# A change to a kernel

A Trainium2 kernel in raw Bass for eight cores. Each change is traced through the code before it is run; then its result is given, and at the end why.

## The inputs

From the reference program:

~~~python
D_MODEL = 1024
BATCH = 1
SEQ = 512
DEPTH = 1
N_META = 16
MLA_HEADS = 8
QK_NOPE_DIM = 128
QK_ROPE_DIM = 64
V_HEAD_DIM = 128
Q_LORA_RANK = 384
KV_LORA_RANK = 256
ROPE_THETA = 10000.0
Q_BLOCK = 128
SOFTMAX_SCALE = (QK_NOPE_DIM + QK_ROPE_DIM) ** -0.5
D_ATTN = MLA_HEADS * V_HEAD_DIM
SSM_HEADS = 16
SSM_HEAD_DIM = 64
SSM_GROUPS = 2
HEADS_PER_GROUP = SSM_HEADS // SSM_GROUPS
SSM_STATE = 128
SSM_CONV = 4
CHUNK = 128
D_SSM = SSM_HEADS * SSM_HEAD_DIM
D_XBC = D_SSM + 2 * SSM_GROUPS * SSM_STATE
D_MIX = D_ATTN + D_SSM
D_FF = 2816
FFN_CONV = 3
EPS = 1e-6
IN_SPLITS = (Q_LORA_RANK, KV_LORA_RANK, QK_ROPE_DIM, D_SSM, D_XBC, SSM_HEADS)
D_IN = sum(IN_SPLITS)
kernel_name = 'hymba_mla_ssd_convffn_layer'
_drawn_inputs = setup_inputs
def setup_inputs(seed: int = 0) -> dict:
    key = jax.random.key(seed)
    ks = jax.random.split(key, 26)
    f32 = jnp.float32
    def nrm(k, shape, scale):
        return scale * jax.random.normal(k, shape, f32)
    def gain(k, n):
        return 1.0 + 0.05 * jax.random.normal(k, (DEPTH, n), f32)
    dt0 = jnp.exp(jax.random.uniform(ks[17], (DEPTH, SSM_HEADS), f32, math.log(1e-3), math.log(1e-1)))
    return {
        'x': nrm(ks[0], (BATCH, SEQ, D_MODEL), 1.0),
        'meta_tokens': nrm(ks[1], (N_META, D_MODEL), 1.0),
        'norm_mix_pre': gain(ks[2], D_MODEL),
        'norm_mix_post': gain(ks[3], D_MODEL),
        'norm_ffn_pre': gain(ks[4], D_MODEL),
        'norm_ffn_post': gain(ks[5], D_MODEL),
        'w_in': nrm(ks[6], (DEPTH, D_MODEL, D_IN), D_MODEL ** -0.5),
        'q_a_norm': gain(ks[7], Q_LORA_RANK),
        'w_uq': nrm(ks[8], (DEPTH, Q_LORA_RANK, MLA_HEADS, QK_NOPE_DIM + QK_ROPE_DIM), Q_LORA_RANK ** -0.5),
        'kv_a_norm': gain(ks[9], KV_LORA_RANK),
        'w_ukv': nrm(ks[10], (DEPTH, KV_LORA_RANK, MLA_HEADS, QK_NOPE_DIM + V_HEAD_DIM), KV_LORA_RANK ** -0.5),
        'attn_out_norm': gain(ks[11], D_ATTN),
        'ssm_conv_w': nrm(ks[12], (DEPTH, SSM_CONV, D_XBC), SSM_CONV ** -0.5),
        'ssm_conv_b': nrm(ks[13], (DEPTH, D_XBC), 0.02),
        'ssm_dt_bias': dt0 + jnp.log(-jnp.expm1(-dt0)),
        'ssm_A_log': jnp.log(jax.random.uniform(ks[14], (DEPTH, SSM_HEADS), f32, 1.0, 16.0)),
        'ssm_D': 1.0 + 0.1 * jax.random.normal(ks[15], (DEPTH, SSM_HEADS), f32),
        'ssm_norm': gain(ks[16], D_SSM),
        'w_out': nrm(ks[18], (DEPTH, D_MIX, D_MODEL), D_MIX ** -0.5),
        'w_up': nrm(ks[19], (DEPTH, D_MODEL, 2 * D_FF), D_MODEL ** -0.5),
        'ffn_conv_w': nrm(ks[20], (DEPTH, FFN_CONV, 2 * D_FF), FFN_CONV ** -0.5),
        'ffn_conv_b': nrm(ks[21], (DEPTH, 2 * D_FF), 0.02),
        'w_down': nrm(ks[22], (DEPTH, D_FF, D_MODEL), D_FF ** -0.5),
    }
def setup_inputs(seed=0):
    import zlib
    import numpy as np
    out = dict(_drawn_inputs(seed))
    spreads = {}
    factors = {'ssm_conv_b': 3.247, 'ffn_conv_b': 3.312}
    for name, (base, spread) in spreads.items():
        noise = np.random.default_rng([zlib.crc32(name.encode()), seed]).standard_normal(out[name].shape)
        drawn = base * np.exp(spread * noise) if base else spread * noise
        out[name] = __import__('jax').numpy.asarray(drawn.astype(out[name].dtype))
    for name, factor in factors.items():
        out[name] = (out[name] * factor).astype(out[name].dtype)
    return out
~~~

## The kernel

This version passes the check below. Parts that the changes do not touch are left out, as marked.

~~~python
from contextlib import ExitStack
import concourse.bass as bass
import numpy as np
from concourse import mybir
F32 = mybir.dt.float32
F32R = mybir.dt.float32r
BF16 = mybir.dt.bfloat16
ALU = mybir.AluOpType
ACT = mybir.ActivationFunctionType
AX = mybir.AxisListType
P = 128
BANK = 512
CORES = 8
D, SEQ, META = 1024, 512, 16
TOK = META + SEQ
OWN = SEQ // CORES
HALO = 2
WIN = OWN + HALO
W0 = TOK - WIN
HALF = TOK // 2
KD = D // P
HEADS, NOPE, ROPE, DV = 8, 128, 64, 128
R_Q, R_KV = 384, 256
KQ, KKV = R_Q // P, R_KV // P
SCALE = float(NOPE + ROPE) ** -0.5
SH, SP, GROUPS, STATE, TAPS = 16, 64, 2, 128, 4
D_SSM = SH * SP
XT = D_SSM // P
# ... lines 29 to 31 left out
PAST = 4
KEYT = PAST + 1
D_FF, FTAPS = 2816, 3
KF = D_FF // P
CF = 2 * KF
UPC = KF // 2
ROWS = HEADS * WIN
RT = 5
RW = 106
CWIN = 70
# ... lines 42 to 51 left out
V_FW = V_CB + CT
V_FB = V_FW + FTAPS * CF
# ... lines 54 to 57 left out
STREAM = (
    [("kd", KD * 80, True), ("kv0", D, True), ("kv1", D, True)]
    + [(f"q{i}", 2 * R_Q, False) for i in range(4)]
# ... lines 61 to 68 stand in the diff
    + [block for c in range(UPC + 1) for block in
       [(f"up{4 * c + i}", D, False) for i in range(4) if c < UPC] + [(f"dn{2 * c - 2 + j}", D, False) for j in range(2) if c]]
)
AT = {name: i for i, (name, _, _) in enumerate(STREAM)}
SPLITS = [name for name, _, split in STREAM if split]
SPLIT_AT = {name: j for j, name in enumerate(SPLITS)}
SLOTS = 10
PARTS = 5
EXTRA = 14
FFN = AT["up0"]
X_PARTS = ((0, 1), (1, 2), (2, 4), (4, 6), (6, 8))
X_PART = [k0 for k0, k1 in X_PARTS for _ in range(k0, k1)]
def slot_at(i):
# ... lines 82 to 85 left out
    turn = (i - FFN - EXTRA) % (SLOTS + EXTRA)
# ... lines 87 to 91 left out
def layer(nc, x_t, x_win, weights, vectors, skip, gains, cos, sin, rope_win, score_mask, y_t):
    with ExitStack() as ctx:
        def sem(name):
            return ctx.enter_context(nc.semaphore(name))
        top = [(nc.sbuf_base + 63) // 64 * 64]
# ... lines 97 to 111 left out
        ones = fixed("ones", [P, P])
        after = fixed("after", [P, P])
        upto = fixed("upto", [WIN, WIN])
# ... lines 115 to 123 left out
        dtm = fixed("dt_past", [P, 2, PAST, SH])
        w_st = fixed("state_weights", [P, PAST, SH])
        acs = fixed("acs", [WIN, 2, SH])
        exp_a = fixed("exp_a", [SH, 1])
        rstd_kv = fixed("rstd_kv", [P, TOK])
        o_x = top[0]
        xhi = fixed("x_hi", [P, KD, TOK], F32R)
        xlo = fixed("x_lo", [P, KD, TOK], F32R)
        o_x_end = top[0]
# ... lines 133 to 139 stand in the diff
        conv = [fixed(f"conv_{i}", [P, TOK]) for i in range(2)]
        tanh_c = fixed("tanh_conv", [P, TOK])
        o_late = top[0]
# ... lines 143 to 145 left out
        o_ctw = top[0]
        ctw = fixed("c_decayed", [P, SH, WIN])
        gpost_rows = fixed("gain_post_rows", [KD, P])
        gpost = fixed("gain_post", [P, KD])
        sums = fixed("square_sums", [P, WIN])
        rstd_w = fixed("rstd_window", [P, 2, WIN])
        rstd_q = fixed("rstd_q", [P, WIN])
        rope_w = fixed("rope_window", [P, WIN])
        ones_r = fixed("ones_rounded", [WIN, P], F32R)
# ... lines 155 to 161 stand in the diff
            assert off * TB + size(shape, dt) <= POOL * TB, name
            return nc.alloc_sbuf_tensor_at(name, shape, dt, offset=pool0 + int(off * TB))
        top[0] += POOL * TB
# ... lines 165 to 167 left out
        kvr = at("kv_raw", [P, KKV, TOK], 0)
        kvsq = at("kv_square", [P, KKV, TOK], 2)
# ... lines 170 to 177 left out
        o_lat = at("o_lat", [P, KKV, ROWS], 23)
# ... lines 179 to 184 left out
        kv_t = at("kv_t", [P, KKV, TOK], 12)
        kv_tok = at("kv_tok", [P, KEYT, R_KV], 14)
# ... lines 187 to 194 left out
        yg = at("y_gated", [P, XT, WIN], 2)
        ssm_t = at("ssm_t", [P, XT, WIN], 4)
        mix_n = at("mix_n", [P, KD, WIN], 1)
        x2g = at("x2_by_gain", [P, KD, WIN], 2)
        gain_b = at("gain_last", [P, D], 5)
# ... lines 200 to 205 stand in the diff
            t = nc.alloc_sbuf_tensor_at(name, shape, dt, offset=off[0])
            off[0] += (size(shape, dt) + 63) // 64 * 64
# ... lines 208 to 213 left out
        h1_own = late("h1_own", [OWN, D])
# ... lines 215 to 226 left out
        probs_lo_end = nc.alloc_sbuf_tensor_at("probs_lo_end", [TOK - PAST * P, ROWS], F32R,
                                               offset=o_late + 4 * KEYT * R_KV)
        assert 4 * (KEYT * R_KV + ROWS) <= 2 * 4 * D
        wlo = [nc.alloc_sbuf_tensor_at(f"weights_lo_{i}", [P, D], F32R, offset=o) for i, o in enumerate(slots)]
        ps = ctx.enter_context(nc.psum_tensor("ps", [P, 8, BANK], F32))
# ... lines 232 to 244 left out
        s_evac = sem("tile_copied")
        s_dtx, s_dtl, s_dt, s_dtt, s_smt = (
            sem(n) for n in ("dt_biased", "dt_log", "dt_ready", "dt_turned", "dt_cols"))
        s_dtm, s_suf, s_wexp, s_wst = sem("dt_masked"), sem("decay_sums"), sem("decay_exps"), sem("state_weights")
        s_kswap, s_kpe = sem("k_pe_swapped"), sem("k_pe_ready")
        s_decm = sem("decays_times_cb")
        s_kvsq, s_kvss, s_rkv, s_kvt, s_kvturn, s_kvtok = (
            sem(n) for n in ("kv_squared", "kv_sums", "rstd_kv", "kv_t_ready", "kv_turned", "kv_tok_ready"))
        s_kpesw, s_kpe2, s_dahi = sem("k_pe_turned_halves"), sem("k_pe_both"), sem("dt_a_hi")
# ... lines 254 to 257 left out
        s_kvhi, s_kvlo, s_kthi, s_ktlo = sem("kv_hi"), sem("kv_lo"), sem("kv_tok_hi"), sem("kv_tok_lo")
        s_plo = sem("probs_lo")
        s_S, s_max, s_exp, s_P, s_T, s_pt = (
            sem(n) for n in ("scores_ready", "max_ready", "exps_ready", "probs_ready", "probs_turned", "probs_t"))
        s_ztanh, s_zs = sem("z_tanh"), sem("z_silu")
        s_ol, s_olc = sem("o_lat_done"), sem("o_lat_copied")
        s_xg, s_gpost = sem("x_window_normed"), sem("gain_post")
        s_osq, s_ocopy, s_osum, s_oss, s_rat, s_at = (
            sem(n) for n in ("o_squared", "o_copied", "o_squares_added", "o_square_sums", "rstd_attn", "attn_t"))
        s_conv, s_tanh, s_silu = sem("conv_done"), sem("conv_tanh"), sem("silu_ready")
# ... lines 268 to 271 left out
        s_amov, s_acsb, s_ctwe, s_ctw, s_seg, s_dect, s_decx, s_dec2, s_skipd, s_cb, s_M = (
            sem(n) for n in ("acs_moving", "acs_broadcast", "acs_exps", "c_decayed", "segments", "segments_subtracted",
# ... lines 274 to 288 left out
        def used(name):
            return s_used, AT[name] + 1
# ... lines 291 to 294 left out
        def pair(b, r=P, w=HALF):
            return ps[0:r, 2 * b:2 * b + 2, 0:w]
# ... lines 297 to 303 left out
        TILES = [("kd", 80, 0), ("kv0", P, 2), ("kv1", P, 4), ("B0", P, 0), ("B1", P, 6)] + \
                [(f"xs{m}", P, 2 - 2 * (m % 2)) for m in range(XT)]
        TILE = {name: n for n, (name, _, _) in enumerate(TILES)}
        BANK_OF = {name: b for name, _, b in TILES}
        CONVS = ["B0", "B1", "C0", "C1"] + [f"xs{m}" for m in range(XT)]
        CONV_CH = {"B0": XT, "B1": XT + 1, "C0": XT + 2, "C1": XT + 3} | {f"xs{m}": m for m in range(XT)}
        ST_SSQ, ST_RQ, ST_NM, ST_DEN, ST_RDEN, ST_LAST, ST_EPS = 0, 2, 4, 10, 16, 42, 60
        eps = stat[:, ST_EPS:ST_EPS + 1]
# ... lines 312 to 364 left out
            def step(ins):
                ins.then_inc(s_pool, 1)
                n[0] += 1
# ... lines 368 to 398 left out
        def _(act):
            sc = nc.scalar
            n = [0]
            def step(ins):
                ins.then_inc(s_act, 1)
                n[0] += 1
# ... lines 405 to 407 left out
            def upper_upto(last):
                while made[0] <= last:
                    j = made[0]
                    made[0] += 1
                    w = STREAM[AT[SPLITS[j]]][1]
                    act.wait_ge(*landed(SPLITS[j]))
                    if before(part_at, j):
                        act.wait_ge(s_used, AT[SPLITS[before(part_at, j)[-1]]] + 1)
                    sc.activation(whi[part_at(j)][:, 0:w], block_of(SPLITS[j]), ACT.Copy).then_inc(s_hi, 1)
# ... lines 417 to 424 left out
            def rstd_of_parts(dst, last, bias, bias_ready, squared, signal):
# ... lines 426 to 429 left out
                sc.activation(dst, dst, ACT.Exp, scale=-0.5).then_inc(signal, 1)
# ... lines 431 to 447 left out
            sc.activation(ones_r[:, :], ones[0:WIN, :], ACT.Copy).then_inc(s_xw, 1)
            sc.activation(xw[:, :, :], x32[:, :, W0:TOK], ACT.Copy).then_inc(s_xw, 1)
# ... lines 450 to 458 left out
            sc.activation(dt_b[:, :], dt_b[:, :], ACT.Ln, bias=1.0).then_inc(s_dtl, 1)
            for j in range(KKV):
                act.wait_ge(s_evac, TILE[f"kv{j}"] + 1)
# ... lines 462 to 466 left out
            sc.activation(smt[0:WIN, PAST, :], ps[0:WIN, 7, PAST * 48:KEYT * 48], ACT.Copy).then_inc(s_smt, 1)
            sc.activation(gpost[:, :], ps[:, 7, KEYT * 48:KEYT * 48 + KD], ACT.Copy).then_inc(s_gpost, 1)
# ... lines 469 to 471 left out
            sc.activation(two(kpe_t[ROPE:P, :]), ps[ROPE:P, 2:4, 0:HALF], ACT.Copy, scale=-1.0).then_inc(s_kpe2, 1)
# ... lines 473 to 475 left out
            sc.activation(w_st[:, :, :], ps[:, 7, 0:PAST * SH].rearrange("p (t h) -> p t h", h=SH), ACT.Exp)\
                .then_inc(s_wexp, 1)
            step(sc.activation(acs[:, 0, :], ps[0:WIN, 7, PAST * SH:KEYT * SH], ACT.Copy))
            sc.activation(acs[:, 1, :], ps[0:WIN, 7, PAST * SH:KEYT * SH], ACT.Exp).then_inc(s_wexp, 1)
            act.wait_ge(s_kvt, KKV)
            act.wait_ge(s_kpe, 1)
            act.wait_ge(s_ropew, 1)
            sc.activation(kv_hi[:, :, :], kv_t[:, :, :], ACT.Copy).then_inc(s_kvhi, 1)
# ... lines 484 to 490 stand in the diff
            act.wait_ge(*used("uk1"))
            for ct in range(KKV):
                sc.activation(two(qlat_hi[:, ct, :]), pair(2 + ct), ACT.Copy).then_inc(s_qlhi, 1)
            upper_upto(SPLIT_AT["B1"])
            def tanh_of(name, w=TOK):
                i = CONVS.index(name)
                act.wait_ge(s_conv, i + 1)
                if i:
                    act.wait_ge(s_silu, i)
                sc.activation(tanh_c[:, 0:w], conv[i % 2][:, 0:w], ACT.Tanh).then_inc(s_tanh, 1)
            def decays(half):
                act.wait_ge(s_dect, half + 1)
                h = slice(HG * half, HG * (half + 1))
                sc.activation(dec[:, h, :], dec[:, h, :], ACT.Exp).then_inc(s_decx, 1)
                act.wait_ge(s_acsb, half + 1)
                sc.activation(ctw[:, h, :].rearrange("p (b h) l -> p b (h l)", b=2), ps[:, 6:8, 0:4 * WIN], ACT.Exp)\
                    .then_inc(s_ctwe, 1)
            def turned(r):
# ... lines 509 to 512 left out
                sc.activation(probs_t[0:TOK - PAST * P, PAST, RW * r:RW * r + w], ps[0:TOK - PAST * P, 5, 0:w],
                              ACT.Copy).then_inc(s_pt, 1)
            for r in range(RT + 1):
                if r < RT:
# ... lines 517 to 520 left out
                    sc.activation(two(probs[r % 2][0:w, :]), pair((r + 1) % 2, w), ACT.Exp, scale=SCALE,
                                  bias=col(ST_NM + r, w), accum_out=col(ST_DEN + r, w)).then_inc(s_exp, 1)
                if r:
                    turned(r - 1)
                if r == 0:
                    tanh_of("B0")
                if r == 2:
                    tanh_of("B1")
                    act.wait_ge(s_kvtok, 1)
# ... lines 530 to 554 stand in the diff
            sc.activation(rstd_w[:, 0, :], rstd_w[:, 0, :], ACT.Exp, scale=-0.5).then_inc(s_rat, 1)
            sc.preload_act_table(ACT.Tanh)
            def xs_copies(m):
                act.wait_ge(s_xturn, m + 1)
                sc.activation(xs_tok[:, m * P:(m + 1) * P], ps[0:WIN, 5, 0:P], ACT.Copy).then_inc(s_xw_tok, 1)
            def state_copy(d):
                act.wait_ge(s_st, d + 1)
                sc.activation(state[:, 2 * d * P:2 * (d + 1) * P], ps[:, 6, 0:2 * P], ACT.Copy).then_inc(s_stc, 1)
            def square_y(g):
                act.wait_ge(s_yg, g + 1)
                t = slice(4 * g, 4 * g + 4)
                sc.activation(sq[1][:, t, :], yg[:, t, :], ACT.Square).then_inc(s_ysq, 1)
# ... lines 567 to 572 stand in the diff
                    sc.activation(b_tok[:, :, 0:STATE], ps[:, 4, :].rearrange("p (t c) -> p t c", c=P), ACT.Copy)\
                        .then_inc(s_btok, 1)
                    act.wait_ge(s_bturn, 2)
                    sc.activation(b_tok[:, :, STATE:], ps[:, 5, :].rearrange("p (t c) -> p t c", c=P), ACT.Copy)\
                        .then_inc(s_btok, 1)
                if 1 <= m <= XT:
# ... lines 579 to 585 left out
            for g in range(GROUPS):
# ... lines 587 to 589 left out
                sc.activation(rstd_w[:, g, :], rstd_w[:, g, :], ACT.Exp, scale=-0.5).then_inc(s_ry, 1)
            act.wait_ge(*used(f"out{2 * KD - 1}"))
# ... lines 592 to 598 left out
            sc.activation(sums[:, :], sums[:, :], ACT.Exp, scale=-0.5).then_inc(s_rpost, 1)
# ... lines 600 to 606 left out
            sc.activation(rstd_w[:, 0, :], rstd_w[:, 0, :], ACT.Exp, scale=-0.5).then_inc(s_rff, 1)
            sc.preload_act_table(ACT.Tanh)
            def value_tap(b):
                act.wait_ge(*used(f"up{4 * b + 3}"))
                if b >= 2:
                    act.wait_ge(s_actf, b - 1)
                w, bias = V_FW + 2 * CF + KF + 2 * b, V_FB + KF + 2 * b
                sc.activation(cv[b % 2][:, 2, :], ps[:, 2 + b % 2, 2:2 + OWN], ACT.Identity, scale=vec[:, w:w + 1],
                              bias=vec[:, bias:bias + 1]).then_inc(s_vtap, 1)
            for b in range(UPC):
# ... lines 617 to 622 left out
                sc.activation(th[b % 2][:, :, :], cv[b % 2][:, 0:2, :], ACT.Tanh).then_inc(s_fth, 1)
            sc.preload_act_table_set("natural_log_exp_and_others")
            done()
            act.wait_ge(*used(f"dn{KF - 1}"))
# ... lines 627 to 634 left out
        def _(dve):
            ve = nc.vector
            n = [0]
            def step(ins):
                ins.then_inc(s_dve, 1)
                n[0] += 1
# ... lines 641 to 643 left out
            def lower_upto(last):
                while made[0] <= last:
                    j = made[0]
                    made[0] += 1
                    w = STREAM[AT[SPLITS[j]]][1]
                    dve.wait_ge(s_hi, j + 1)
                    ve.tensor_tensor(lower_of(SPLITS[j]), block_of(SPLITS[j]),
                                     whi[part_at(j)][:, 0:w].bitcast(F32), ALU.subtract).then_inc(s_lo, 1)
# ... lines 652 to 656 left out
            def over_l(ap):
                return ap.unsqueeze(2).broadcast_to([WIN, SH, WIN])
            def over_h(ap):
                return ap.unsqueeze(1).broadcast_to([WIN, SH, WIN])
# ... lines 661 to 680 left out
            dve.wait_ge(*used("kd"))
            step(ve.tensor_tensor(two(dt_a[:, :]), ps[ROPE:80, 0:2, 0:HALF], two(rstd_b[ROPE:80, :]), ALU.mult))
            dve.wait_ge(s_xw, 2)
            ve.tensor_tensor(two(kraw[:, :]), pair(0, ROPE), two(rstd_b[0:ROPE, :]), ALU.mult).then_inc(s_evac, 1)
            done()
            ve.tensor_scalar(dt_a[:, :], dt_a[:, :], vec[0:SH, V_DTB:V_DTB + 1], None, ALU.add).then_inc(s_dtx, 1)
            ve.tensor_tensor(xg[:, :, :], xg[:, :, :], rstd_b[:, TOK - CWIN:TOK].unsqueeze(1).broadcast_to([P, KD, CWIN]),
                             ALU.mult).then_inc(s_xg, 1)
            dve.wait_ge(*used("kv0"))
            ve.tensor_tensor(two(kvr[:, 0, :]), pair(1), two(rstd_b[:, :]), ALU.mult).then_inc(s_evac, 1)
# ... lines 691 to 696 left out
            ve.tensor_scalar(sm[32:32 + SH, :], sm[0:SH, :], exp_a[:, 0:1], -1.0, ALU.mult, ALU.mult).then_inc(s_dt, 1)
            dve.wait_ge(s_tab, 16 * 6)
            step(ve.tensor_tensor(kpe_t[0:ROPE, :], kraw[:, :], cos_t[:, :], ALU.mult))
            dve.wait_ge(*used("kv1"))
            ve.tensor_tensor(two(kvr[:, 1, :]), pair(2), two(rstd_b[:, :]), ALU.mult).then_inc(s_evac, 1)
# ... lines 702 to 704 left out
            ve.tensor_tensor(kpe_t[0:ROPE, :], kpe_t[0:ROPE, :], ktmp[:, :], ALU.add).then_inc(s_kpe, 1)
            dve.wait_ge(*used("q3"))
# ... lines 707 to 712 left out
            ve.tensor_copy(da_hi[:, :], smt[0:WIN, PAST, 32:48]).then_inc(s_dahi, 1)
            dve.wait_ge(s_dahi, 1)
            ve.tensor_tensor(da_lo[:, :], smt[0:WIN, PAST, 32:48], da_hi[:, :].bitcast(F32), ALU.subtract).then_inc(s_dahi, 1)
# ... lines 716 to 726 left out
            dve.wait_ge(*used("uq1"))
# ... lines 728 to 731 left out
            for b in range(2):
                dve.wait_ge(*used(f"uq{2 * b + 2}"))
                ve.tensor_tensor(qnope[:, b * HALF:(b + 1) * HALF].rearrange("p (h q) -> p h q", q=WIN),
                                 ps[:, 2 + b, 0:HALF].rearrange("p (h q) -> p h q", q=WIN),
                                 over_heads(rstd_q[:, :], P, HEADS // 2), ALU.mult).then_inc(s_qnope, 1)
            lower_upto(SPLIT_AT["B0"])
            dve.wait_ge(s_kvhi, 1)
            dve.wait_ge(s_kvturn, 1)
            ve.tensor_tensor(kv_lo[:, :, :], kv_t[:, :, :], kv_hi[:, :, :].bitcast(F32), ALU.subtract).then_inc(s_kvlo, 1)
            for ct in range(KKV):
                dve.wait_ge(s_qlhi, ct + 1)
# ... lines 743 to 751 stand in the diff
                i, b = CONVS.index(name), CONVS.index(name) % 2
                c = CONV_CH[name]
                window = name[0] == "C"
                if i >= 2:
                    dve.wait_ge(s_conv, i - 1)
                if window:
                    dve.wait_ge(*used("C1"))
                    w, src = WIN, ps[:, 6, int(name[1]) * CWIN + CWIN - WIN - TAPS + 1:(int(name[1]) + 1) * CWIN]
                else:
                    dve.wait_ge(*used(name))
                    w, src = TOK, xpad[b]
                    bank = BANK_OF[name]
                    ve.tensor_tensor(two(xpad[b][:, TAPS - 1:TAPS - 1 + TOK]), ps[:, bank:bank + 2, 0:HALF], two(rstd_b[:, :]),
                                     ALU.mult).then_inc(s_evac, 1)
                    if name in ("xs0", "xs1"):
                        step(ve.memset(xpad[b][:, 0:TAPS - 1], 0.0))
                        done()
                    dve.wait_ge(s_evac, TILE[name] + 1)
                if i >= 2:
                    dve.wait_ge(s_silu, i - 1)
                if i - 2 >= CONVS.index("xs0"):
                    dve.wait_ge(s_xturn, i - 2 - CONVS.index("xs0") + 1)
                cvt = conv[b][:, 0:w]
                def tap(t):
                    return vech[:, t * CT + c:t * CT + c + 1]
                step(ve.tensor_scalar(cvt, src[:, TAPS - 1:TAPS - 1 + w], tap(TAPS - 1), tap(TAPS),
                                      ALU.mult, ALU.add))
                for t in range(TAPS - 1):
                    done()
                    ins = ve.scalar_tensor_tensor(cvt, src[:, t:t + w], tap(t), cvt, ALU.mult, ALU.add)
                    if t < TAPS - 2:
                        step(ins)
                    else:
                        ins.then_inc(s_conv, 1)
            def silu(name):
                i = CONVS.index(name)
                w = WIN if name[0] == "C" else TOK
                dst = {"B": b_t, "C": c_t}[name[0]][:, int(name[1]), :] if name[0] in "BC" else conv[i % 2][:, :]
                dve.wait_ge(s_tanh, i + 1)
                ve.scalar_tensor_tensor(dst, tanh_c[:, 0:w], 1.0, conv[i % 2][:, 0:w], ALU.add, ALU.mult)\
                    .then_inc(s_silu, 1)
            def segments(half):
                h = slice(HG * half, HG * (half + 1))
                dve.wait_ge(s_seg, half + 1)
                dve.wait_ge(s_wexp, 2)
                ve.tensor_tensor(dec[:, h, :].rearrange("p (b h) l -> p b h l", b=2),
                                 ps[0:WIN, 6:8, 0:4 * WIN].rearrange("p b (h l) -> p b h l", l=WIN),
                                 acs[:, 0, h].rearrange("p (b h) -> p b h", b=2).unsqueeze(3)
                                 .broadcast_to([WIN, 2, 4, WIN]), ALU.subtract).then_inc(s_dect, 1)
            def decayed(g):
                h = slice(HG * g, HG * (g + 1))
                dve.wait_ge(s_ctwe, g + 1)
                dve.wait_ge(s_silu, CONVS.index("C1") + 1)
                ve.tensor_tensor(ctw[:, h, :], ctw[:, h, :], over_heads(c_t[:, g, :], P, HG), ALU.mult).then_inc(s_ctw, 1)
                dve.wait_ge(s_decx, g + 1)
                ve.tensor_tensor(dec[:, h, :], dec[:, h, :], smt[0:WIN, PAST, h].unsqueeze(2).broadcast_to([WIN, HG, WIN]),
                                 ALU.mult).then_inc(s_dec2, 1)
            def probs_lower(r):
# ... lines 810 to 812 left out
                ve.tensor_tensor(probs_lo[:, :, q], ps[:, 4, 0:PAST * w].rearrange("p (t q) -> p t q", q=w),
                                 probs_t[:, 0:PAST, q].bitcast(F32), ALU.subtract).then_inc(s_plo, 1)
                ve.tensor_tensor(probs_lo_end[:, q], ps[0:k, 5, 0:w], probs_t[0:k, PAST, q].bitcast(F32), ALU.subtract)\
                    .then_inc(s_plo, 1)
            convolve("B0")
            for r in range(RT):
                w = rows(r)
                dve.wait_ge(s_S, r + 1)
# ... lines 821 to 828 stand in the diff
                ve.tensor_scalar(probs[r % 2][0:w, :], probs[r % 2][0:w, :], col(ST_RDEN + r, w), None, ALU.mult)\
                    .then_inc(s_P, 1)
                if r:
                    probs_lower(r - 1)
                if r == 0:
                    silu("B0")
                if r == 1:
# ... lines 836 to 846 stand in the diff
                                     ALU.subtract).then_inc(s_ktlo, 1)
# ... lines 848 to 869 stand in the diff
                t = slice(4 * g, 4 * g + 4)
                dve.wait_ge(s_yps, g + 1)
                dve.wait_ge(s_zs, 1)
                ve.scalar_tensor_tensor(yg[:, t, :].rearrange("p t q -> p (t q)"), zs[:, t, :].rearrange("p t q -> p (t q)"),
# ... lines 874 to 880 left out
                                 ps[:, 4, :].rearrange("p (t h e) -> p t h e", h=2, e=SP), w, ALU.mult)\
                    .then_inc(s_xdte, 1)
# ... lines 883 to 890 stand in the diff
                        ve.tensor_tensor(attn_t[:, :, :], attn_t[:, :, :], over_tiles(rstd_w[:, 0, :], HEADS), ALU.mult)\
                            .then_inc(s_at, 1)
# ... lines 893 to 899 stand in the diff
                                     dec[:, :, :].rearrange("p (g h) l -> p g h l", g=GROUPS),
                                     ps[0:WIN, 7, 0:GROUPS * WIN].rearrange("p (g l) -> p g l", l=WIN).unsqueeze(2)
                                     .broadcast_to([WIN, GROUPS, HG, WIN]), ALU.mult).then_inc(s_decm, 1)
                if m == 2:
                    ve.tensor_tensor(skip_d[:, :, :], over_h(ident[0:WIN, 0:WIN]), over_l(skip_b[:, :]), ALU.mult)\
                        .then_inc(s_skipd, 1)
                if m == 4:
                    dve.wait_ge(s_skipd, 1)
                    dve.wait_ge(s_decm, 1)
                    ve.tensor_tensor(dec[:, :, :], dec[:, :, :], skip_d[:, :, :], ALU.add).then_inc(s_M, 1)
# ... lines 910 to 918 left out
            for g in range(GROUPS):
# ... lines 920 to 922 left out
                ve.tensor_tensor(ssm_t[:, t, :], yg[:, t, :], over_tiles(rstd_w[:, g, :], 4), ALU.mult).then_inc(s_ssm, 1)
# ... lines 924 to 931 left out
            for half in range(2):
# ... lines 933 to 935 left out
                ve.tensor_tensor(h1[:, t, :], mix_n[:, t, :], xw[:, t, :], ALU.add).then_inc(s_h1, 1)
# ... lines 937 to 941 left out
            for i in range(4):
                t = slice(2 * i, 2 * i + 2)
                ve.tensor_tensor(x2t[:, t, :], x2g[:, t, :], over_tiles(rstd_w[:, 0, :], 2), ALU.mult).then_inc(s_x2, 1)
            def ffn_chunk(b):
                dve.wait_ge(*used(f"up{4 * b + 3}"))
                if b >= 2:
                    dve.wait_ge(s_actf, b - 1)
                src, dst = (ps[:, 6 + b % 2, :], ps[:, 2 + b % 2, :]), cv[b % 2]
                for t in (2, 1, 0):
                    for i in (0, 1, 3) if t == 2 else range(4):
                        j = 2 * b + i % 2
                        if i < 2:
                            w, bias = vecf[:, t, j:j + 1], vecf[:, FTAPS, j:j + 1]
                        else:
                            w = vec[:, V_FW + t * CF + KF + j:V_FW + t * CF + KF + j + 1]
                            bias = vec[:, V_FB + KF + j:V_FB + KF + j + 1]
# ... lines 958 to 970 left out
            def gate(b):
                dst, out = cv[b % 2], act[:, 2 * b:2 * b + 2, :]
# ... lines 973 to 995 left out
        def _(pe):
            mm = nc.tensor.matmul
# ... lines 998 to 1001 left out
            def turn(out_ap, in_ap, k):
                return nc.tensor.transpose(out_ap, in_ap, ident[0:k, 0:k])
# ... lines 1004 to 1054 left out
            pe.wait_ge(s_evac, TILE["kv0"] + 1)
# ... lines 1056 to 1070 left out
            turn(ps[:, 7, KEYT * 48:KEYT * 48 + KD], gpost_rows[:, :], KD).then_inc(s_dtt, 1)
            pe.wait_ge(s_kvsq, KKV)
# ... lines 1073 to 1094 left out
            for i in range(5):
                pe.wait_ge(*landed(f"uq{i}"))
                for c in range(min(2, 9 - chunk)):
                    part, k = chunk // KQ, chunk % KQ
                    w = block_of(f"uq{i}")[:, c * BANK:(c + 1) * BANK]
                    if part == 0:
                        for h in range(HEADS):
                            for half in range(2):
                                ins = mm(ps[half * H:(half + 1) * H, 4 + h // 4, h % 4 * WIN:(h % 4 + 1) * WIN],
# ... lines 1104 to 1108 left out
                    if chunk == KQ:
                        dt_sums()
                        pe.wait_ge(s_kpe2, 1)
# ... lines 1112 to 1128 stand in the diff
                    h = 4 * i + hh
                    for ct in range(KKV):
                        for half in range(2):
                            w0 = hh * R_KV + ct * P + half * H
                            ins = mm(ps[half * H:(half + 1) * H, 4 + 2 * ct + i, hh * WIN:(hh + 1) * WIN],
# ... lines 1134 to 1153 left out
            def z_cols(k):
                pe.wait_ge(*landed(f"z{k}"))
                by_channels(6, block_of(f"z{k}"), xg[:, k, xwin], k == 0, k == KD - 1).then_inc(s_used, 1)
            def masked_segments(half):
                for b in range(2):
                    h = HG * half + 4 * b
                    mm(ps[0:WIN, 6 + b, 0:4 * WIN], ones_r[:, 0:WIN], acs_hi[:, h:h + 4, :], start=True, stop=False)
                    mm(ps[0:WIN, 6 + b, 0:4 * WIN], ones_r[:, 0:WIN], acs_lo[:, h:h + 4, :], start=False, stop=False)
                    ins = mm(ps[0:WIN, 6 + b, 0:4 * WIN], ident_bf[0:WIN, 0:WIN],
                             later_bf[:, :].unsqueeze(1).broadcast_to([WIN, 4, WIN]), start=False, stop=True)
                ins.then_inc(s_seg, 1)
            def sums_to_all(half):
                for b in range(2):
                    h = HG * half + 4 * b
                    mm(ps[:, 6 + b, 0:4 * WIN], ones_r[:, :], acs_hi[:, h:h + 4, :], start=True, stop=False)
                    ins = mm(ps[:, 6 + b, 0:4 * WIN], ones_r[:, :], acs_lo[:, h:h + 4, :], start=False, stop=True)
                ins.then_inc(s_acsb, 1)
            def state_c():
                for i in range(2):
                    pe.wait_ge(*landed(f"C{i}"))
                    for kk in range(4):
                        k = 4 * i + kk
                        ins = by_channels(6, block_of(f"C{i}")[:, kk * GROUPS * STATE:(kk + 1) * GROUPS * STATE], xg[:, k, :],
                                          k == 0, k == KD - 1, GROUPS)
                    ins.then_inc(s_used, 1)
            def turn_when_ready(r):
                pe.wait_ge(s_P, r + 1)
                if r:
                    pe.wait_ge(s_plo, 2 * r)
                turn_probs(r)
            tile("B0")
            pe.wait_ge(s_kvlo, 1)
            pe.wait_ge(s_qllo, KKV)
            scores(0)
            tile("B1")
# ... lines 1189 to 1234 stand in the diff
                w = block_of(f"uv{i}")
                for hh in range(4):
                    h = 4 * i + hh
                    for ct in range(KKV):
                        o = (hh * KKV + ct) * DV
                        for half in range(2):
                            ins = mm(ps[half * H:(half + 1) * H, 4 + i, hh * WIN:(hh + 1) * WIN], w[:, o + half * H:o + half * H + H],
# ... lines 1242 to 1247 stand in the diff
                    pe.wait_ge(s_xdte, m)
                    pe.wait_ge(s_xw_tok, m)
                else:
                    pe.wait_ge(s_btok, GROUPS)
                x = conv[CONVS.index(f"xs{m}") % 2]
                for t in range(PAST):
                    turn(ps[:, 4, t * P:(t + 1) * P], x[:, t * P:(t + 1) * P], P)
                turn(ps[0:WIN, 5, 0:P], x[:, win], P).then_inc(s_xturn, 1)
# ... lines 1256 to 1266 left out
            def y_cols(g):
                pe.wait_ge(s_stc, (g + 1) * (XT // 2 // GROUPS))
                pe.wait_ge(s_M, 1)
                pe.wait_ge(s_ctw, GROUPS)
                pe.wait_ge(s_xw_tok, (g + 1) * (XT // GROUPS))
# ... lines 1272 to 1281 left out
            def y_sums(g):
                pe.wait_ge(s_ysq, g + 1)
                for t in range(4):
                    ins = mm(ps[:, g, 0:WIN], ones[:, :], sq[1][:, 4 * g + t, :], start=t == 0, stop=t == 3)
                ins.then_inc(s_yss, 1)
            for m in range(XT):
                if m < 2:
                    pe.wait_ge(s_olc, 2 * KKV)
                else:
# ... lines 1291 to 1311 stand in the diff
                    y_cols(0)
            pe.wait_ge(s_at, 1)
            pe.wait_ge(s_evac, TILE["xs6"] + 1)
            for k in range(3):
                out_cols(k, attn_t[:, k, :])
            turn_values(XT - 1)
# ... lines 1318 to 1322 left out
            pe.wait_ge(s_evac, TILE["xs7"] + 1)
# ... lines 1324 to 1383 left out
def weight_blocks(w_in, w_uq, w_ukv, w_out, w_up, w_down):
# ... lines 1385 to 1392 left out
    state_c = k_tiles(wxbc[:, (XT + GROUPS) * P:])
# ... lines 1394 to 1436 left out
    for core in range(CORES):
# ... lines 1438 to 1464 left out
~~~

## The check

Each version is built for the chip and then run in the instruction-level simulator with its race detector on. The run must end, and the outputs must be finite and agree with the reference within bounds. A version can fail by a data race, a semaphore race, a deadlock, NaN or inf, wrong values, a read of memory that it has not written, or a refusal by the build. The simulator fills memory that was never written with NaN and refuses most reads of bytes that still belong to an earlier tile.

## Change 1, to the kernel above

~~~diff
--- before.py
+++ after.py
@@ -61,8 +61,8 @@
     + [(f"uq{i}", min(2, 9 - 2 * i) * BANK, False) for i in range(5)]
     + [(f"uk{i}", 4 * R_KV, False) for i in range(2)]
     + [("B0", D, True), ("B1", D, True)]
+    + [(f"z{k}", D, False) for k in range(KD)]
     + [("C0", D, False), ("C1", D, False)]
-    + [(f"z{k}", D, False) for k in range(KD)]
     + [(f"uv{i}", 4 * KKV * DV, False) for i in range(2)]
     + [(f"xs{m}", D, True) for m in range(XT)]
     + [(f"out{k}", D, False) for k in range(2 * KD)]
@@ -133,7 +133,6 @@
         whi = [fixed(f"weights_hi_{i}", [P, D], F32R) for i in range(PARTS)]
         b_t = fixed("b_t", [P, GROUPS, TOK])
         c_t = fixed("c_t", [P, GROUPS, WIN])
-        o_b_tok = top[0]
         b_tok = fixed("b_tok", [P, PAST, GROUPS * STATE])
         zs = fixed("z_silu", [P, XT, WIN])
         xpad = [fixed(f"xpad_{i}", [P, TAPS - 1 + TOK + 1]) for i in range(2)]
@@ -155,7 +154,6 @@
         da_hi = fixed("dt_a_hi", [WIN, SH], F32R)
         da_lo = fixed("dt_a_lo", [WIN, SH], F32R)
         acs_hi = nc.alloc_sbuf_tensor_at("acs_moving_hi", [WIN, SH, WIN], F32R, offset=o_ctw)
-        acs_lo = nc.alloc_sbuf_tensor_at("acs_moving_lo", [WIN, SH, WIN], F32R, offset=o_b_tok)
         pool0 = top[0]
         POOL = 28
         def at(name, shape, off, dt=F32):
@@ -200,6 +198,7 @@
         dec = at("decay", [WIN, SH, WIN], 26)
         skip_d = at("skip_diagonal", [WIN, SH, WIN], 7)
         xs_tok = at("xs_tok", [WIN, D_SSM], 18)
+        acs_lo = at("acs_moving_lo", [WIN, SH, WIN], 20, F32R)
         state = at("state", [P, D_SSM], 20)
         off = [o_x]
         def late(name, shape, dt=F32):
@@ -484,7 +483,7 @@
             act.wait_ge(s_kvturn, 1)
             for b in range(2):
                 step(sc.activation(kv_tok[:, 2 * b:2 * b + 2, :], ps[:, b, :].rearrange("p (t c) -> p t c", c=R_KV), ACT.Copy))
-            sc.activation(kv_tok[0:TOK - PAST * P, 4, :], ps[0:TOK - PAST * P, 6, 0:R_KV], ACT.Copy)\
+            sc.activation(kv_tok[0:TOK - PAST * P, 4, :], ps[0:TOK - PAST * P, 7, 0:R_KV], ACT.Copy)\
                 .then_inc(s_kvtok, 1)
             upper_upto(SPLIT_AT["B0"])
             sc.preload_act_table(ACT.Tanh)
@@ -530,25 +529,24 @@
                     sc.activation(kv_tok_hi[:, 0:PAST, :], kv_tok[:, 0:PAST, :], ACT.Copy).then_inc(s_kthi, 1)
                     sc.activation(kv_tok_hi[0:TOK - PAST * P, PAST, :], kv_tok[0:TOK - PAST * P, PAST, :], ACT.Copy)\
                         .then_inc(s_kthi, 1)
-                if r == 3:
-                    tanh_of("C0", WIN)
-                    tanh_of("C1", WIN)
-                    decays(0)
                 if r == 4:
-                    decays(1)
-            upper_upto(SPLIT_AT["xs0"])
-            act.wait_ge(*used("z7"))
-            sc.activation(zs[:, :, :].rearrange("p (a t) q -> p a (t q)", a=2), pair(3), ACT.Tanh, scale=0.5).then_inc(s_ztanh, 1)
+                    act.wait_ge(*used("z7"))
+                    sc.activation(zs[:, :, :].rearrange("p (a t) q -> p a (t q)", a=2), pair(3), ACT.Tanh, scale=0.5)\
+                        .then_inc(s_ztanh, 1)
+                    upper_upto(SPLIT_AT["xs0"])
+            tanh_of("C0", WIN)
+            tanh_of("C1", WIN)
+            sc.preload_act_table_set("natural_log_exp_and_others")
             upper_upto(SPLIT_AT["xs1"])
-            sc.preload_act_table_set("natural_log_exp_and_others")
-            for ct in range(KKV):
-                for h in range(2):
-                    act.wait_ge(s_ol, 2 * ct + h + 1)
-                    sc.activation(o_lat[:, ct, h * HALF:(h + 1) * HALF], ps[:, 2 * ct + h, 0:HALF], ACT.Copy)\
+            for h in range(2):
+                for ct in range(KKV):
+                    act.wait_ge(s_ol, 2 * h + ct + 1)
+                    sc.activation(o_lat[:, ct, h * HALF:(h + 1) * HALF], ps[:, 2 * h + ct, 0:HALF], ACT.Copy)\
                         .then_inc(s_olc, 1)
             act.wait_ge(*used("uv1"))
             sc.activation(sq[0][:, :, :].rearrange("p (a h) q -> p a (h q)", a=2), pair(2), ACT.Square).then_inc(s_osq, 1)
             upper_upto(SPLIT_AT["xs3"])
+            decays(0)
             act.wait_ge(s_oss, 1)
             step(sc.activation(rstd_w[:, 0, :], ps[:, 6, 0:WIN], ACT.Ln, scale=1.0 / D, bias=eps))
             done()
@@ -567,6 +565,8 @@
             for m in range(XT + 2):
                 if m < XT:
                     upper_upto(SPLIT_AT["xs0"] + min(XT - 1, m + 3))
+                    if m == 2:
+                        decays(1)
                     tanh_of(f"xs{m}")
                 if m == 0:
                     act.wait_ge(s_bturn, 1)
@@ -743,9 +743,6 @@
                 ve.tensor_tensor(two(qlat_lo[:, ct, :]), pair(2 + ct), two(qlat_hi[:, ct, :].bitcast(F32)), ALU.subtract)\
                     .then_inc(s_qllo, 1)
             lower_upto(SPLIT_AT["B1"])
-            dve.wait_ge(s_dahi, 2)
-            for dst, src in ((acs_hi, da_hi), (acs_lo, da_lo)):
-                ve.tensor_tensor(dst[:, :, :], over_h(upto[:, :]), over_l(src[:, :].bitcast(F32)), ALU.mult).then_inc(s_amov, 1)
             dve.wait_ge(s_wexp, 1)
             ve.tensor_tensor(w_st[:, :, :], w_st[:, :, :], dtm[:, 0, :, :], ALU.mult).then_inc(s_wst, 1)
             def convolve(name):
@@ -821,8 +818,6 @@
                 step(ve.tensor_reduce(col(ST_NM + r, w), pair((r + 1) % 2, w), AX.XY, ALU.max))
                 done()
                 ve.tensor_scalar(col(ST_NM + r, w), col(ST_NM + r, w), -SCALE, None, ALU.mult).then_inc(s_max, 1)
-                if r >= 3:
-                    segments(r - 3)
                 dve.wait_ge(s_exp, r + 1)
                 step(ve.reciprocal(col(ST_RDEN + r, w), col(ST_DEN + r, w)))
                 done()
@@ -836,11 +831,7 @@
                     convolve("B1")
                 if r == 2:
                     silu("B1")
-                    convolve("C0")
-                    convolve("C1")
                 if r == 3:
-                    silu("C0")
-                    silu("C1")
                     dve.wait_ge(s_kthi, 2)
                     k = TOK - PAST * P
                     ve.tensor_tensor(kv_tok_lo[:, 0:PAST, :], kv_tok[:, 0:PAST, :], kv_tok_hi[:, 0:PAST, :].bitcast(F32),
@@ -848,22 +839,27 @@
                     ve.tensor_tensor(kv_tok_lo[0:k, PAST, :], kv_tok[0:k, PAST, :], kv_tok_hi[0:k, PAST, :].bitcast(F32),
                                      ALU.subtract).then_inc(s_ktlo, 1)
                 if r == 4:
-                    decayed(0)
+                    dve.wait_ge(s_ztanh, 1)
+                    ve.scalar_tensor_tensor(zs[:, :, :].rearrange("p (a t) q -> p a (t q)", a=2),
+                                            zs[:, :, :].rearrange("p (a t) q -> p a (t q)", a=2), 1.0, pair(3),
+                                            ALU.add, ALU.mult).then_inc(s_zs, 1)
+                    dve.wait_ge(s_dahi, 2)
+                    for dst, src in ((acs_hi, da_hi), (acs_lo, da_lo)):
+                        ve.tensor_tensor(dst[:, :, :], over_h(upto[:, :]), over_l(src[:, :].bitcast(F32)), ALU.mult)                            .then_inc(s_amov, 1)
+                    lower_upto(SPLIT_AT["xs0"])
             probs_lower(RT - 1)
-            decayed(1)
-            lower_upto(SPLIT_AT["xs0"])
-            dve.wait_ge(s_ztanh, 1)
-            ve.scalar_tensor_tensor(zs[:, :, :].rearrange("p (a t) q -> p a (t q)", a=2),
-                                    zs[:, :, :].rearrange("p (a t) q -> p a (t q)", a=2), 1.0, pair(3),
-                                    ALU.add, ALU.mult).then_inc(s_zs, 1)
-            lower_upto(SPLIT_AT["xs1"])
+            convolve("C0")
+            convolve("C1")
+            silu("C0")
+            silu("C1")
+            segments(0)
             dve.wait_ge(s_osq, 1)
             ve.tensor_tensor(attn_t[:, :, :].rearrange("p (a h) q -> p a h q", a=2),
                              pair(2).rearrange("p a (h q) -> p a h q", q=WIN),
                              vec[:, V_ATT:V_ATT + HEADS].rearrange("p (a h) -> p a h", a=2).unsqueeze(3)
                              .broadcast_to([P, 2, HEADS // 2, WIN]), ALU.mult).then_inc(s_ocopy, 1)
             ve.tensor_reduce(sums[:, :], sq[0][:, :, :].rearrange("p h q -> p q h"), AX.X, ALU.add).then_inc(s_osum, 1)
-            lower_upto(SPLIT_AT["xs3"])
+            lower_upto(SPLIT_AT["xs1"])
             def over_tiles(ap, n):
                 return ap.unsqueeze(1).broadcast_to([P, n, WIN])
             def gate_y(g):
@@ -883,8 +879,8 @@
             dve.wait_ge(s_wst, 1)
             for m in range(XT + 1):
                 if m < XT:
-                    lower_upto(SPLIT_AT["xs0"] + min(XT - 1, m + 3))
                     convolve(f"xs{m}")
+                    lower_upto(SPLIT_AT["xs0"] + min(XT - 1, m + 2))
                     if m == 1:
                         dve.wait_ge(s_rat, 1)
                         dve.wait_ge(s_ocopy, 1)
@@ -893,7 +889,12 @@
                     silu(f"xs{m}")
                 if m:
                     weigh(m - 1)
+                if m == 0:
+                    decayed(0)
+                if m == 1:
+                    segments(1)
                 if m == 3:
+                    decayed(1)
                     dve.wait_ge(s_cb, 1)
                     dve.wait_ge(s_dec2, GROUPS)
                     ve.tensor_tensor(dec[:, :, :].rearrange("p (g h) l -> p g h l", g=GROUPS),
@@ -1112,17 +1113,18 @@
                 ins.then_inc(s_used, 1)
             pe.wait_ge(s_kvt, KKV)
             pe.wait_ge(s_rq, 1)
+            pe.wait_ge(s_wexp, 2)
             for t in range(KEYT):
                 w = key_rows(t)
                 for j in range(KKV):
                     c = (t % 2) * R_KV + j * P
-                    ins = turn(ps[0:w, t // 2 if t < PAST else 6, c:c + P], kv_t[:, j, t * P:t * P + w], P)
+                    ins = turn(ps[0:w, t // 2 if t < PAST else 7, c:c + P], kv_t[:, j, t * P:t * P + w], P)
             ins.then_inc(s_kvturn, 1)
             pe.wait_ge(s_qpe, 1)
-            pe.wait_ge(s_kvtok, 1)
-            pe.wait_ge(s_wexp, 2)
             for i in range(2):
                 pe.wait_ge(s_qnope, i + 1)
+                if i:
+                    pe.wait_ge(s_kvtok, 1)
                 pe.wait_ge(*landed(f"uk{i}"))
                 w = block_of(f"uk{i}")
                 for hh in range(4):
@@ -1189,46 +1191,43 @@
             pe.wait_ge(s_evac, TILE["B0"] + 1)
             scores(1)
             turn_when_ready(0)
+            pe.wait_ge(s_evac, TILE["B1"] + 1)
+            for k in range(3):
+                z_cols(k)
             pe.wait_ge(s_exp, 1)
             scores(2)
             turn_when_ready(1)
-            pe.wait_ge(s_evac, TILE["B1"] + 1)
-            state_c()
+            for k in range(3, 6):
+                z_cols(k)
             pe.wait_ge(s_exp, 2)
             scores(3)
             turn_when_ready(2)
-            pe.wait_ge(s_conv, CONVS.index("C1") + 1)
-            pe.wait_ge(s_amov, 2)
-            masked_segments(0)
+            for k in range(6, KD):
+                z_cols(k)
             pe.wait_ge(s_exp, 3)
             scores(4)
-            pe.wait_ge(s_dect, 1)
-            sums_to_all(0)
             turn_when_ready(3)
-            pe.wait_ge(s_ctwe, 1)
-            masked_segments(1)
-            pe.wait_ge(s_dect, 2)
-            sums_to_all(1)
-            pe.wait_ge(s_ctwe, 2)
-            for k in range(4):
-                z_cols(k)
-            turn_when_ready(4)
-            for k in range(4, KD):
-                z_cols(k)
-            pe.wait_ge(s_plo, 2 * RT)
-            pe.wait_ge(s_ktlo, 2)
-            pe.wait_ge(s_exp, RT)
-            for ct in range(KKV):
-                for h in range(2):
+            def latent_out(h):
+                for ct in range(KKV):
                     for t in range(KEYT):
                         k = key_rows(t)
-                        out = ps[:, 2 * ct + h, 0:HALF]
+                        out = ps[:, 2 * h + ct, 0:HALF]
                         c, q = slice(ct * P, (ct + 1) * P), slice(h * HALF, (h + 1) * HALF)
                         lower = probs_lo[:, t, q] if t < PAST else probs_lo_end[:, q]
                         mm(out, kv_tok_hi[0:k, t, c], probs_t[0:k, t, q], start=t == 0, stop=False)
                         mm(out, kv_tok_hi[0:k, t, c], lower, start=False, stop=False)
                         ins = mm(out, kv_tok_lo[0:k, t, c], probs_t[0:k, t, q], start=False, stop=t == KEYT - 1)
                     ins.then_inc(s_ol, 1)
+            pe.wait_ge(s_exp, 4)
+            pe.wait_ge(s_plo, 2 * 3)
+            pe.wait_ge(s_ktlo, 2)
+            latent_out(0)
+            turn_when_ready(4)
+            pe.wait_ge(s_zs, 1)
+            state_c()
+            pe.wait_ge(s_exp, RT)
+            pe.wait_ge(s_plo, 2 * RT)
+            latent_out(1)
             for i in range(2):
                 pe.wait_ge(s_olc, 2 * KKV - 1 + i)
                 pe.wait_ge(*landed(f"uv{i}"))
@@ -1242,6 +1241,9 @@
                                      o_lat[:, ct, h * WIN:(h + 1) * WIN], start=ct == 0 and hh == 0,
                                      stop=ct == KKV - 1 and hh == 3)
                 ins.then_inc(s_used, 1)
+            pe.wait_ge(s_conv, CONVS.index("C1") + 1)
+            pe.wait_ge(s_amov, 2)
+            masked_segments(0)
             def turn_values(m):
                 pe.wait_ge(s_silu, CONVS.index(f"xs{m}") + 1)
                 if m:
@@ -1291,21 +1293,30 @@
                     pe.wait_ge(s_evac, TILE[f"xs{m}"] - 1)
                 tile(f"xs{m}")
                 if m == 0:
-                    pe.wait_ge(s_osum, 1)
-                    pe.wait_ge(s_zs, 1)
-                    mm(ps[:, 6, 0:WIN], ones[:, :], sums[:, :], start=True, stop=True).then_inc(s_oss, 1)
+                    pe.wait_ge(s_dect, 1)
+                    sums_to_all(0)
                     pe.wait_ge(s_ocopy, 1)
                     for g in range(GROUPS):
                         for t in range(PAST):
                             ins = turn(ps[:, 4 + g, t * P:(t + 1) * P], b_t[:, g, t * P:(t + 1) * P], P)
                         ins.then_inc(s_bturn, 1)
+                    pe.wait_ge(s_osum, 1)
+                    pe.wait_ge(s_ctwe, 1)
+                    mm(ps[:, 6, 0:WIN], ones[:, :], sums[:, :], start=True, stop=True).then_inc(s_oss, 1)
+                if m == 1:
+                    pe.wait_ge(s_ctwe, 1)
+                    pe.wait_ge(s_rat, 1)
+                    masked_segments(1)
                 if m == 2:
-                    pe.wait_ge(s_zs, 1)
+                    pe.wait_ge(s_dect, 2)
+                    sums_to_all(1)
+                if m:
+                    turn_values(m - 1)
+                if m == 2:
+                    pe.wait_ge(s_ctwe, 2)
                     for g in range(GROUPS):
                         ins = mm(ps[0:WIN, 7, g * WIN:(g + 1) * WIN], b_t[:, g, win], c_t[:, g, :], start=True, stop=True)
                     ins.then_inc(s_cb, 1)
-                if m:
-                    turn_values(m - 1)
                 if m >= 3 and m % 2:
                     past_state((m - 3) // 2)
                 if m == XT - 1:
~~~

### Trace

1. Hunks in order.
- STREAM: z0..z7 move before C0, C1.
- `acs_lo` leaves `o_b_tok` for pool offset 20, where `state` also starts.
- ACT `kv_tok` tail reads bank 7, not 6.
- ACT: z tanh moves into r == 4; C tanhs follow the loop; `o_lat` copies run h outer; `decays(0)` follows xs3, `decays(1)` is at m == 2.
- DVE: `acs_hi/lo` products and z gating move to r == 4; C convolutions, silus and `segments(0)` follow the loop; lowers shift; `decayed(0)`, `segments(1)`, `decayed(1)` go to m = 0, 1, 3.
- - PE: key turn uses bank 7 behind `s_wexp` 2; uk1 waits `s_kvtok`; z goes between scores; latents are split by half; `masked_segments(0)` moves to just before the xs loop, `masked_segments(1)` and both sums into it, and C·B at m == 2 behind `turn_values`.

2. Stream order. Indices: uk1 13, B0 14, B1 15, z0..z7 16..23, C0 24, C1 25, uv 26..27, xs0 28. `used` means `s_used >= AT + 1`, so PE must retire blocks in that order. PE issues B0, B1, z0-2, z3-5, z6-7, C0 and C1 in `state_c`, uv, xs. The order agrees. If slots turn over every ten blocks (`slot_at` is left out), xs0 needs z2 used, xs1 z3, xs3 z5, xs5 z7, xs6 C0. ACT's `upper_upto(SPLIT_AT["xs0"])` follows its wait for z7, and xs1 to xs3 need nothing later.

3. Bank 7 for the key turn. Is decay data still there? `w_st` and both `acs` reads end in `s_wexp` 2, which PE now awaits before turning. ACT's wait on `s_kvturn` stands after those reads, so there is no cycle. The uk outputs use bank `4 + 2 * ct + i`: i = 0 writes 4 and 6, i = 1 writes 5 and 7. The turned tail is in 7, and `if i: pe.wait_ge(s_kvtok, 1)` protects it. Banks 0 and 1 are next written by B0, after that same wait. The hazard is covered.

4. z in banks 6, 7. B1 occupied them. `s_evac >= TILE["B1"] + 1` = 5 comes from DVE's r = 1 convolve, which needs scores(1) and turn(0), both issued before the wait. No loop forms. z7 lets ACT do tanh at r = 4; DVE gates after `s_ztanh`; `state_c` overwrites bank 6 only after `s_zs` 1. ACT's tanh stands after `turned(3)`, and PE turn(3) depends on neither z event.

5. Latents, first half. `latent_out(0)` writes banks 0, 1, last read as scores(3). `s_exp` 4 ends ACT's read, and the DVE max precedes that exp. Columns 0..263 touch r = 0 (0..105), r = 1 (106..211), r = 2 (212..317); `s_plo` 6 means three lowers finished, each after its probs_t copy. `s_ktlo` 2 comes at DVE r = 3. ACT's r = 3 copy writes from 318, disjoint. The second half writes banks 2, 3 after `s_exp` 5 and `s_plo` 10.

6. Does the copy count match? `s_ol` rises (h0,ct0), (h0,ct1), (h1,ct0), (h1,ct1); ACT waits `2 * h + ct + 1` = 1, 2, 3, 4 and reads the same bank number. uv0 needs heads 0-3, columns 0..263, ready at `s_olc` 2, and waits 3. uv1 waits 4. xs0 in banks 2, 3 waits 4 too.

7. C path. PE waits `s_zs`, issues C0, C1. DVE has finished `probs_lower(4)`, since PE turn(4) is issued ahead of `s_zs` and needs only `s_P` 5 and `s_plo` 8. Convolve C0 needs silu 1, C1 silu 2. ACT tanh C0 needs conv 3; silu C0 needs tanh 3; tanh C1 needs silu 3; silu C1 needs tanh 4. The chain advances. Only then does ACT copy `o_lat`, which releases uv; latent(1) needs nothing from C's tanh. No cycle.

8. Segments half 0. PE waits conv 4 and amov 2, then writes 6, 7: C's reader is finished. DVE `segments(0)` waits `s_seg` 1, standing before its `s_osq` wait. ACT does the square, uppers to xs3, then `decays(0)` on `s_dect` 1. PE tile xs0 has its lower from r = 4, then sums_to_all(0) raises `s_acsb` 1. The square-sum matmul waits `s_osum` and `s_ctwe` 1 before bank 6. ACT then reads it. The b_t turns rely on silu B1: convolve C1 waited `s_silu` 2 and PE saw `s_conv` 4.

9. Half 1. At m = 1 PE waits `s_rat` 1, after ACT's Ln of bank 6, so masked_segments(1) is safe. DVE `segments(1)` ends m = 1, after `weigh(0)`; PE issues the segments before turn_values(0), so both arrive. At m = 2 PE waits `s_dect` 2, sums; ACT does `decays(1)` before tanh xs2; PE turn_values(1) wants silu xs1, xdte 1 and xw_tok 1, all from m = 1. Then `s_ctwe` 2 guards C·B in bank 7. DVE `decayed(1)` at m = 3 awaits ctwe 2 and decx 2, then cb.

10. Lowers. DVE m lowers xs(m+2): xs2 at m = 0, xs3 at m = 1, xs7 at m = 5. PE tile m needs the lower from DVE m - 2, whose convolve needs only tile m - 2. ACT uppers reach m + 3. No starvation.

11. Overlays. `acs_hi` shares `ctw`: ACT writes half 0 after `s_acsb` 1, while masked_segments(1) reads heads 8..15; disjoint. Half 1 is written after `s_acsb` 2. `acs_lo` is 16·66·4 = 4224 bytes; the old place spilled past the 4096 bytes of `b_tok` into `zs`, which now is filled earlier, so the move removes that clash. At 20, with a 2112-byte unit if kv_raw and kv_square abut, it ends at 22, below `o_lat` at 23 and above `xs_tok` at 18. `state` is copied after `s_st` from past_state(0) at m = 3, behind sums_to_all(1) at m = 2; the Trainium skill's TensorE page says matmuls complete in program order.

12. Who held 20..22 before r = 4? Those allocations are left out. The write stands after `s_S` 5 and `s_zs`, so score operands are dead; probs_t, probs_lo, kv_tok_hi or xg there would be spoiled. The printed lines place none of them there.

13. Weighing: no printed count or bank clashes, and every moved read has its wait. The riskiest access is the early `acs_lo` write at pool offset 20; on the score-operand side it is closed by `dve.wait_ge(s_S, r + 1)` at r = 4, with some doubt left for unseen tensors. The forecast is that it passes.

Verdict before the run: it passes the check (chance of passing: 76 in 100).

### Result

The version passed the check. It also gave the right result on a Trainium2 chip.

## Why change 1 passed

A near version failed with a data race:

~~~text
PsumBankConflict: PSUM bank conflict (core 0): Activation READ(ps) and the earlier PE WRITE(ps) both use PSUM bank 6, partitions 0-31, and nothing orders them: the earlier instruction is PE instruction #872 and engine Activation is only synchronized with PE instructions through #871.
Prior Instruction I-2481 :  PE Matmult wait:S[o_squares_added]>=1 out=[dt.float32@ps_set+3336:[[4096, 128], [1, 66]]] in=[dt.float32@square_sums_94_set:[[66, 128], [1, 66]], dt.float32@ones_54_set:[[128, 128], [1, 128]]] start_tensor_calc=True stop_tensor_calc=True tile_size=(128, 128) tile_position=(0, 0)  update:S[o_square_sums]++1
[cut]
~~~

From that version to this one (the hunks that bear on the fault; 5 others are left out):

~~~diff
--- before.py
+++ after.py
@@ -550,5 +549,5 @@
             decays(0)
             act.wait_ge(s_oss, 1)
-            step(sc.activation(rstd_w[:, 0, :], ps[:, 6, 4 * WIN:5 * WIN], ACT.Ln, scale=1.0 / D, bias=eps))
+            step(sc.activation(rstd_w[:, 0, :], ps[:, 6, 0:WIN], ACT.Ln, scale=1.0 / D, bias=eps))
             done()
             sc.activation(rstd_w[:, 0, :], rstd_w[:, 0, :], ACT.Exp, scale=-0.5).then_inc(s_rat, 1)
@@ -1297,6 +1296,4 @@
                     pe.wait_ge(s_dect, 1)
                     sums_to_all(0)
-                    pe.wait_ge(s_osum, 1)
-                    mm(ps[:, 6, 4 * WIN:5 * WIN], ones[:, :], sums[:, :], start=True, stop=True).then_inc(s_oss, 1)
                     pe.wait_ge(s_ocopy, 1)
                     for g in range(GROUPS):
@@ -1304,4 +1301,7 @@
                             ins = turn(ps[:, 4 + g, t * P:(t + 1) * P], b_t[:, g, t * P:(t + 1) * P], P)
                         ins.then_inc(s_bturn, 1)
+                    pe.wait_ge(s_osum, 1)
+                    pe.wait_ge(s_ctwe, 1)
+                    mm(ps[:, 6, 0:WIN], ones[:, :], sums[:, :], start=True, stop=True).then_inc(s_oss, 1)
                 if m == 1:
                     pe.wait_ge(s_ctwe, 1)
~~~

The place most easily broken is PSUM bank 6 around `sums_to_all(0)`. ACT's `decays(0)` takes its `Exp` from `ps[:, 6:8, 0:4 * WIN]` once `s_acsb` is 1, and PE also puts the square sums in bank 6. This version waits `pe.wait_ge(s_ctwe, 1)` before that matmul, and `s_ctwe` is the increment of that very `Exp`. ACT's `Ln` then waits `s_oss`, and PE waits `s_rat` before `masked_segments(1)`.

The near version issued the matmul straight after `sums_to_all(0)`, into columns 4·66 = 264 on, waiting only for `s_osum`. The message's offset 3336 is 6·512 + 264, and its wait `o_squares_added` and update `o_square_sums` name that matmul. The Activation instruction is cut off. It is likely the `decays(0)` `Exp`, ordered by `s_acsb` only through PE #871, since the `Ln` waits for `s_oss`.

The rule, from the message and the Trainium skill's PSUM page: two engines may not touch one bank and quadrant unordered, even at disjoint columns.

The kernel before change 1 kept `acs_lo` at `o_b_tok`: 4224 bytes over a 4096-byte `b_tok`, 128 bytes into `zs`, which in the new order is filled before `masked_segments(1)` reads. The printed hunks do not show where the near version had it; offset 20 removes the overlap.

The trace in hindsight. The forecast was right. Step 8 decided it by naming `s_ctwe` 1 ahead of the bank 6 matmul, though step 13 ranked `acs_lo` as riskier.

Step 7, "DVE has finished `probs_lower(4)`": false when PE issues C0; `s_zs` is raised inside r == 4, before `probs_lower(RT - 1)`. DVE's later `convolve("C0")` does follow it.

Step 10, "whose convolve needs only tile m - 2": false; from xs2 on it also waits `s_xturn`. For xs2 that is 1, from `turn_values(0)` at PE m = 1, so no cycle arises.

Steps 2, 11 and 12 rest partly on left-out slots, the unit size and pool tensors. The simulator pass, with the right result on the chip, settles the doubt over offset 20 for this kernel.

To carry over. When a small matmul result is moved into a PSUM bank that another engine is reading, check for a wait on that reader's completion before the matmul; disjoint columns of the bank do not replace it.
